# A change to a kernel

A Trainium2 kernel in Tile. Each change is traced through the code before it is run; then its result is given, and at the end why.

## The inputs

From the reference program:

~~~python
D_MODEL = 1024
BATCH = 1
SEQ = 512
DEPTH = 2
GRID_W = 64
CTX_LEN = 256
N_MIXERS = 4
HEAD_DIM = 64
GQA_HEADS = 16
GQA_KV_HEADS = 4
CONV_WIDTH = 31
DIFF_HEADS = 8
DIFF_V_DIM = 2 * HEAD_DIM
SWA_HEADS = 16
SWA_KV_HEADS = 4
WINDOW = 128
Q_BLOCK = 128
D_FF = 4 * D_MODEL
ROPE_THETA = 10000.0
EPS = 1e-6
NEG_INF = -1e30
kernel_name = 'hybrid_interleaved_dit_prefix_trunk'
_drawn_inputs = setup_inputs
def setup_inputs(seed: int = 0) -> dict:
    key = jax.random.key(seed)
    ks = iter(jax.random.split(key, 48))
    D = D_MODEL
    def nrm(shape, scale):
        return jax.random.normal(next(ks), shape, jnp.float32) * scale
    def gain(shape):
        return 1.0 + nrm(shape, 0.02)
    nA, nB, nC, nD = (_n_layers_of(m) for m in range(N_MIXERS))
    gqa_w = (GQA_HEADS + 2 * GQA_KV_HEADS) * HEAD_DIM
    swa_w = (SWA_HEADS + 2 * SWA_KV_HEADS) * HEAD_DIM
    return {
        'x': nrm((BATCH, SEQ, D), 1.0),
        'c': nrm((BATCH, D), 1.0),
        'ctx': nrm((BATCH, CTX_LEN, D), 1.0),
        'c_ctx': nrm((D,), 1.0),
        'norm1_g': gain((DEPTH, D)),
        'norm2_g': gain((DEPTH, D)),
        'mod_w': nrm((DEPTH, D, 6 * D), 0.5 * D ** -0.5),
        'mod_b': nrm((DEPTH, 6 * D), 0.02),
        'mlp_up': nrm((DEPTH, D, D_FF), D ** -0.5),
        'mlp_down': nrm((DEPTH, D_FF, D), D_FF ** -0.5),
        'gqa_w_qkv': nrm((nA, D, gqa_w), D ** -0.5),
        'gqa_q_g': gain((nA, HEAD_DIM)),
        'gqa_k_g': gain((nA, HEAD_DIM)),
        'gqa_w_o': nrm((nA, GQA_HEADS * HEAD_DIM, D), (GQA_HEADS * HEAD_DIM) ** -0.5),
        'conv_w_pw1': nrm((nB, D, 2 * D), D ** -0.5),
        'conv_b_pw1': nrm((nB, 2 * D), 0.02),
        'conv_w_dw': nrm((nB, CONV_WIDTH, D), CONV_WIDTH ** -0.5),
        'conv_b_dw': nrm((nB, D), 0.02),
        'conv_ln_g': gain((nB, D)),
        'conv_ln_b': nrm((nB, D), 0.02),
        'conv_w_pw2': nrm((nB, D, D), D ** -0.5),
        'conv_b_pw2': nrm((nB, D), 0.02),
        'diff_w_qkv': nrm((nC, D, 3 * DIFF_HEADS * DIFF_V_DIM), D ** -0.5),
        'diff_q_g': gain((nC, HEAD_DIM)),
        'diff_k_g': gain((nC, HEAD_DIM)),
        'diff_lam_q1': nrm((nC, HEAD_DIM), 0.1),
        'diff_lam_k1': nrm((nC, HEAD_DIM), 0.1),
        'diff_lam_q2': nrm((nC, HEAD_DIM), 0.1),
        'diff_lam_k2': nrm((nC, HEAD_DIM), 0.1),
        'diff_subln_g': gain((nC, DIFF_V_DIM)),
        'diff_w_o': nrm((nC, DIFF_HEADS * DIFF_V_DIM, D), (DIFF_HEADS * DIFF_V_DIM) ** -0.5),
        'swa_w_qkv': nrm((nD, D, swa_w), D ** -0.5),
        'swa_q_g': gain((nD, HEAD_DIM)),
        'swa_k_g': gain((nD, HEAD_DIM)),
        'swa_sink': nrm((nD, SWA_HEADS), 0.5),
        'swa_w_o': nrm((nD, SWA_HEADS * HEAD_DIM, D), (SWA_HEADS * HEAD_DIM) ** -0.5),
    }
def setup_inputs(seed=0):
    import zlib
    import numpy as np
    out = dict(_drawn_inputs(seed))
    spreads = {}
    factors = {'ctx': 5.129,
     'norm1_g': 8.0,
     'norm2_g': 4.345,
     'gqa_q_g': 8.0,
     'gqa_k_g': 8.0,
     'conv_b_pw1': 64.0,
     'conv_b_dw': 64.0,
     'conv_ln_g': 64.0,
     'conv_ln_b': 64.0,
     'conv_b_pw2': 64.0}
    for name, (base, spread) in spreads.items():
        noise = np.random.default_rng([zlib.crc32(name.encode()), seed]).standard_normal(out[name].shape)
        drawn = base * np.exp(spread * noise) if base else spread * noise
        out[name] = jnp.asarray(drawn.astype(out[name].dtype))
    for name, factor in factors.items():
        out[name] = (out[name] * factor).astype(out[name].dtype)
    return out
~~~

## The kernel

This version passes the check below. Parts that the changes do not touch are left out, as marked.

~~~python
from contextlib import ExitStack
import numpy as np
import concourse.bass as bass
import concourse.tile as tile
from concourse import mybir
from concourse._compat import with_exitstack
F32 = mybir.dt.float32
F32R = mybir.dt.float32r
AF = mybir.ActivationFunctionType
ALU = mybir.AluOpType
AX = mybir.AxisListType
PSUM = bass.MemoryType.PSUM
P = 128
D = 1024
NT = D // P
SEQ = 512
CTX = 256
DFF = 4096
HD = 64
NH = 16
NKV = 4
NKEY = CTX + SEQ
NKT = NKEY // P
TAPS = 31
PAD = TAPS // 2
EPS = 1e-6
NPH = 4
NGRP = D * NPH // P
NBLK = 9
NU = 16
NSPLIT = 0
PAR = [("cc", 16), ("b01", 16), ("modb", 96), ("n1g", 16), ("n2g", 16), ("bpw1", 16), ("bdw", 8), ("lng", 8), ("lnb", 8), ("bpw2", 8)]
POFF = {}
_o = 0
for _n, _w in PAR:
    POFF[_n] = (_o, _w)
    _o += _w
NPAR = _o
HS = [slice(0, 256), slice(256, 512)]
CST = [("ident", P), ("sel", 2), ("cos", 4 * 32), ("sin", 4 * 32), ("qg", HD), ("kg", HD), ("i32", 32)]
COFF = {}
# ... lines 42 to 45 left out
NCST = _o
@with_exitstack
def trunk(ctx: ExitStack, tc: tile.TileContext, par, cst, xT, cT, modp, modt, wqkv, wo, up, down, pw1, wtoe, pw2, out):
    nc = tc.nc
    pers = ctx.enter_context(tc.tile_pool(name="pers", bufs=1))
    wraw = ctx.enter_context(tc.tile_pool(name="wraw", bufs=2))
    whl = ctx.enter_context(tc.tile_pool(name="whl", bufs=4))
    sm = ctx.enter_context(tc.tile_pool(name="sm", bufs=4))
    tp = ctx.enter_context(tc.tile_pool(name="tp", bufs=1))
    def tmp(n=512, dt=F32):
        return tp.tile([P, n], dt, tag="t", name="t", bufs=6)
    ps = ctx.enter_context(tc.tile_pool(name="ps", bufs=1, space=PSUM))
    rr = [0]
    def mm_bank():
        i = rr[0] % 5
        rr[0] += 1
        if i < 3:
            return ps.tile([P, 512], F32, tag="mm", name="mm", bufs=3)
        return ps.tile([P, 512], F32, tag="pv", name="pv", bufs=2)
    def ms_bank():
        return ps.tile([P, 512], F32, tag="ms", name="ms", bufs=1)
    par_t = pers.tile([P, NPAR], F32, name="par_t")
    nc.sync.dma_start(par_t, par)
    def pcol(name, i=0, n=1):
        o, _ = POFF[name]
        return par_t[:, o + i:o + i + n]
    cst_t = pers.tile([P, NCST], F32, name="cst_t")
    nc.sync.dma_start(cst_t, cst)
    ident = cst_t[:, 0:P]
    sel = cst_t[0:4, P:P + 2]
    ones = pers.tile([P, P], F32, name="ones")
    nc.vector.memset(ones, 1.0)
    inv_d = pers.tile([P, P], F32, name="inv_d")
    nc.vector.memset(inv_d, 1.0 / D)
    ones_r = pers.tile([P, P], F32R, name="ones_r")
    nc.scalar.copy(ones_r, ones)
    def act_set(name):
        tc.keep_in_program_order(nc.scalar.preload_act_table_set(name))
    sil = pers.tile([P, NT, 2], F32, name="sil")
    sil4 = pers.tile([P, NT * 4 + 96], F32R, name="sil4")
# ... lines 86 to 90 left out
    sbc = pers.tile([P, D], F32, name="sbc")
    for i in range(2):
        dg = tmp()
        nc.vector.tensor_tensor(out=dg.rearrange("p (k q) -> p k q", k=4), in0=ident.unsqueeze(1).to_broadcast([P, 4, P]),
                                in1=sil[:, 4 * i:4 * i + 4, 0:1].to_broadcast([P, 4, P]), op=ALU.mult)
        sb = ps.tile([P, 512], F32, tag="mm", name="mm", bufs=3)
        nc.tensor.matmul(sb, lhsT=ones, rhs=dg, start=True, stop=True)
        nc.scalar.copy(sbc[:, i * 512:(i + 1) * 512], sb)
    act_set("natural_log_exp_and_others")
    hh = [pers.tile([P, SEQ], F32R, name=f"hh{j}") for j in range(NT)]
    hl = [pers.tile([P, SEQ], F32R, name=f"hl{j}") for j in range(NT)]
    def split(raw):
        res = []
        for i in range(2):
            hi = whl.tile([P, 1024], F32R, tag="whi", name="whi")
            lo = whl.tile([P, 1024], F32R, tag="wlo", name="wlo")
            r = raw[:, i * 1024:(i + 1) * 1024]
            nc.scalar.copy(hi, r)
            nc.vector.tensor_tensor(out=lo, in0=r, in1=hi.bitcast(F32), op=ALU.subtract)
            res.append((hi, lo))
        def at(o, n):
            hi, lo = res[o // 1024]
            o %= 1024
            return hi[:, o:o + n], lo[:, o:o + n]
        return at
    wlist = []
    for c in (2, 0, 1):
        for h in range(2):
            wlist.append(wqkv[c, h])
    for i in range(4):
        wlist.append(wo[i])
    def mlp_order():
        seq = [("u", 0), ("u", 1)]
        for g in range(8):
            seq.append(("d", g))
            if g + 2 < 8:
                seq.append(("u", g + 2))
        return seq
    def mlp_w(l):
        for kind, g in mlp_order():
            for i in range(2):
                wlist.append(up[l, 2 * g + i] if kind == "u" else down[l, g, i])
    mlp_w(0)
    for i in range(8):
        wlist.append(pw1[i])
    for i in range(4):
        wlist.append(pw2[i])
    mlp_w(1)
    wready = []
    wpos = [0]
    def w_fetch():
        if wpos[0] < len(wlist):
            raw = wraw.tile([P, 2048], F32, tag="raw", name="raw")
            nc.sync.dma_start(raw, wlist[wpos[0]])
            wpos[0] += 1
            wready.append(split(raw))
    def w_next(ahead=1):
        while len(wready) < 1 + ahead and wpos[0] < len(wlist):
            w_fetch()
        return wready.pop(0)
    def rsqrt_small(v, n):
        s = sm.tile([P, 8], F32, tag="s1", name="s1")
        nc.scalar.activation(s[:, :n], v, AF.Ln)
        r0 = sm.tile([P, 8], F32, tag="s2", name="s2")
        nc.scalar.activation(r0[:, :n], s[:, :n], AF.Exp, scale=-0.5)
        t = sm.tile([P, 8], F32, tag="s3", name="s3")
        nc.vector.tensor_tensor(out=t[:, :n], in0=r0[:, :n], in1=r0[:, :n], op=ALU.mult)
        nc.vector.scalar_tensor_tensor(out=t[:, :n], in0=t[:, :n], scalar=-0.5, in1=v, op0=ALU.mult, op1=ALU.mult)
        r = sm.tile([P, 8], F32, tag="s4", name="s4")
        nc.vector.scalar_tensor_tensor(out=r[:, :n], in0=t[:, :n], scalar=1.5, in1=r0[:, :n], op0=ALU.add, op1=ALU.mult)
        return r
    def rstd_bcast(sqs, st, rb):
        nt = sum(q.shape[1] for q in sqs) // P
        i = 0
        for q in sqs:
            for t in range(q.shape[1] // P):
                nc.tensor.matmul(st[:, i:i + 1], lhsT=q[:, t * P:(t + 1) * P], rhs=inv_d[:, 0:1], start=True, stop=True)
                i += 1
        v = sm.tile([P, 8], F32, tag="s0", name="s0")
        nc.vector.tensor_scalar(out=v[:, :nt], in0=st[:, :nt], scalar1=EPS, scalar2=None, op0=ALU.add)
        r = rsqrt_small(v[:, :nt], nt)
        dg = tmp()
        nc.vector.tensor_tensor(
            out=dg[:, :nt * P].rearrange("p (t q) -> p t q", t=nt),
            in0=ident.unsqueeze(1).to_broadcast([P, nt, P]),
            in1=r[:, :nt].unsqueeze(2).to_broadcast([P, nt, P]), op=ALU.mult)
        nc.tensor.matmul(rb, lhsT=ones, rhs=dg[:, :nt * P], start=True, stop=True)
    class SqAcc:
        def __init__(self, eng):
            self.t = [None, None]
            self.eng = eng
        def add(self, src, hf):
            s = tmp(256)
            nc.scalar.activation(s, src, AF.Square)
            if self.t[hf] is None:
                self.t[hf] = pers.tile([P, 256], F32, tag="sqa", name="sqa", bufs=4)
                self.eng.tensor_copy(self.t[hf], s)
            else:
                self.eng.tensor_tensor(out=self.t[hf], in0=self.t[hf], in1=s, op=ALU.add)
    def norm_half(sq, hf, A, B):
        if hf == 0:
            norm_half.sn = ps.tile([P, 2, 512], F32, tag="sn", name="sn", bufs=1)
        rb = norm_half.sn[:, hf, 0:256]
        rstd_bcast([sq.t[hf]], norm_half.sn[:, hf, 256:258], rb)
        for j in range(NT):
            modulate(x[j][:, HS[hf]], rb, A(j), B(j), hh[j][:, HS[hf]], hl[j][:, HS[hf]], 256)
    def pair_gemm(evac, after):
        ws = [w_next(1), w_next(1)]
        accs = [mm_bank() for _ in range(4)]
        for hf in range(2):
            hs = HS[hf]
            for k in range(NT):
                for i in range(4):
                    passes(accs[i][:, hs], *ws[i // 2](k * 256 + i % 2 * P, P), hh[k][:, hs], hl[k][:, hs],
                           k == 0, k == NT - 1)
            if evac is not None:
                for i in range(4):
                    evac(i, hf, accs[i][:, hs])
            if after is not None:
                after(hf)
        return accs
    def modulate(src, rb, A, B, hi, lo, n):
        t = tmp()
        nc.vector.scalar_tensor_tensor(out=t[:, :n], in0=src, scalar=A, in1=rb[:, :n], op0=ALU.mult, op1=ALU.mult)
        nc.scalar.activation(hi, t[:, :n], AF.Identity, bias=B)
        nc.vector.scalar_tensor_tensor(out=lo, in0=t[:, :n], scalar=B, in1=hi.bitcast(F32), op0=ALU.add, op1=ALU.subtract)
    def passes(acc, ahi, alo, bhi, blo, first, last):
        nc.tensor.matmul(acc, lhsT=ahi, rhs=bhi, start=first, stop=False)
        nc.tensor.matmul(acc, lhsT=ahi, rhs=blo, start=False, stop=False)
        nc.tensor.matmul(acc, lhsT=alo, rhs=bhi, start=False, stop=last)
    mcol = pers.tile([P, 12, NT], F32, name="mcol")
    gcol = pers.tile([P, 12, NT], F32, name="gcol")
    modi = {}
    def mod_slot(l, v):
        return l * 6 + v
    mod_raw = []
    def mod_fetch():
        if len(mod_raw) + mod_pos[0] < len(mod_units):
            idx, b, i = mod_units[mod_pos[0] + len(mod_raw)]
            raw = wraw.tile([P, 1024], F32, tag="mraw", name="mraw", bufs=2)
            nc.sync.dma_start(raw, modt[idx, b, :, i * 1024:(i + 1) * 1024])
            mod_raw.append(raw)
    def mod_unit(raw, idx, b, i, pool):
# ... lines 234 to 244 left out
        part = sm.tile([P, 4], F32, tag="mp", name="mp")
# ... lines 246 to 253 left out
    def mod_final(l, v):
        s = mod_slot(l, v)
        mb = pcol("modb", l * 48 + v * 8, 8)
        nc.vector.tensor_tensor(out=mcol[:, s], in0=mcol[:, s], in1=mb, op=ALU.add)
        if v in (1, 4):
            g = pcol("n1g" if v == 1 else "n2g", l * 8, 8)
            nc.vector.scalar_tensor_tensor(out=gcol[:, s], in0=mcol[:, s], scalar=1.0, in1=g, op0=ALU.add, op1=ALU.mult)
    MODV = [(0, 2), (0, 3), (0, 4), (0, 5)] + [(1, v) for v in range(6)]
    mod_units = [(i, b, h) for i in range(10) for b in range(4) for h in range(2)]
    mod_pos = [0]
    def mod_run(k, pool=None):
        for _ in range(k):
            if mod_pos[0] < len(mod_units):
                while len(mod_raw) < 2 and len(mod_raw) + mod_pos[0] < len(mod_units):
                    mod_fetch()
                u = mod_units[mod_pos[0]]
                mod_pos[0] += 1
                mod_unit(mod_raw.pop(0), *u, pool)
                mod_fetch()
    def col(l, v, j):
        return mcol[:, mod_slot(l, v), j:j + 1]
    def acol(l, v, j):
        return gcol[:, mod_slot(l, v), j:j + 1]
    def relu2(mp, at, key, acc):
        r = tmp()
        nc.scalar.activation(r, acc, AF.Relu)
        ah = mp.tile([P, SEQ], F32R, tag="ah", name="ah", bufs=10)
        al = mp.tile([P, SEQ], F32R, tag="al", name="al", bufs=10)
        nc.scalar.activation(ah, r, AF.Square)
        a = tmp()
        nc.vector.tensor_tensor(out=a, in0=acc, in1=r, op=ALU.mult)
        nc.vector.tensor_tensor(out=al, in0=a, in1=ah.bitcast(F32), op=ALU.subtract)
        at[key] = (ah, al)
    def mlp(l, after):
        final = after is None
        sq = SqAcc(nc.vector)
        with tc.tile_pool(name=f"mlp{l}", bufs=1) as mp:
# ... lines 291 to 333 left out
    with ExitStack() as st0:
        ap = st0.enter_context(tc.tile_pool(name="ap", bufs=1))
        def mod_load(b):
            res = []
            for v in range(2):
                src = modp[b * 2 + v]
                if b == 2:
                    t = wraw.tile([P, 2048], F32, tag="raw", name="raw")
                    nc.sync.dma_start(t, src)
                    res.append([t[:, 0:1024], t[:, 1024:2048]])
                else:
                    pair = [ap.tile([P, 1024], F32, tag="q4", name="mraw0", bufs=4) for _ in range(2)]
# ... lines 346 to 349 left out
        def matvec(b, v, pair, pr):
            for q in range(4):
                raw = pair[q // 2][:, q % 2 * 512:(q % 2 + 1) * 512]
                hi = ap.tile([P, 512], F32R, tag="u", name="mhi", bufs=NU)
                lo = ap.tile([P, 512], F32R, tag="u", name="mlo", bufs=NU)
# ... lines 355 to 362 left out
        ab = pers.tile([P, 4, 2, 2, 2], F32, name="ab")
# ... lines 364 to 378 left out
        sn0 = ps.tile([P, 2, 512], F32, tag="sn", name="sn", bufs=1)
# ... lines 380 to 383 left out
        for i in range(4):
            t = ap.tile([P, 2 * CTX], F32, tag="u", name="cx", bufs=NU)
# ... lines 386 to 389 left out
        m0 = mod_load(0)
        wkv = [w_next(0), w_next(0)]
        x0 = []
        for j in range(NT):
            t = ap.tile([P, SEQ], F32, tag="kk", name="x0", bufs=8)
            nc.sync.dma_start(t, xT[:, j])
            x0.append(t)
        m1 = mod_load(1)
        m2 = mod_load(2)
        m3 = mod_load(3)
        mod_block(0, m0)
        for j in range(NT):
            for hf in range(2):
                sqx.add(x0[j][:, HS[hf]], hf)
        rbc_s = ap.tile([P, CTX], F32, name="rbc_s")
        rbx_s = ap.tile([P, SEQ], F32, tag="vt", name="rbx_s")
        rbc = mm_bank()
        rstd_bcast([sqc.t[0]], col_bank[:, 0:2], rbc[:, 0:CTX])
        nc.scalar.copy(rbc_s, rbc[:, 0:CTX])
        rbx = mm_bank()
        rstd_bcast(sqx.t, col_bank[:, 2:6], rbx)
        nc.scalar.copy(rbx_s, rbx)
        tq = ap.tile([P, 4, 2, HD], F32, name="tq")
        tk = ap.tile([P, 4, 2, HD], F32, name="tk")
        for t_, gname in ((tk, "kg"), (tq, "qg")):
            go = COFF[gname][0]
            for ci, cn in enumerate(("cos", "sin")):
                co = COFF[cn][0]
                for hf in range(2):
                    nc.gpsimd.tensor_tensor(
                        out=t_[:, :, ci, hf * 32:(hf + 1) * 32],
                        in0=cst_t[:, co:co + 128].rearrange("p (t d) -> p t d", t=4),
                        in1=cst_t[:, go + hf * 32:go + (hf + 1) * 32].unsqueeze(1).to_broadcast([P, 4, 32]),
                        op=ALU.mult)
        kg = cst_t[:, COFF["kg"][0]:COFF["kg"][0] + HD]
        hc = [None] * NT
        kv_acc = []
        for b in range(4):
            if b:
                mod_block(b, (m0, m1, m2, m3)[b])
            for j in (2 * b, 2 * b + 1):
                t = ap.tile([P, 2, CTX], F32R, tag="u", name="hc", bufs=NU)
                modulate(cx[j], rbc_s, ab[:, b, 0, j % 2, 1:2], ab[:, b, 1, j % 2, 1:2], t[:, 0], t[:, 1], CTX)
                hc[j] = t
                modulate(x0[j], rbx_s, ab[:, b, 0, j % 2, 0:1], ab[:, b, 1, j % 2, 0:1], hh[j], hl[j], SEQ)
            if b == 0:
                kv_acc = [mm_bank() for _ in range(5)] + [sn0[:, 0]]
            for t in range(NKT):
                for j in (2 * b, 2 * b + 1):
                    w1, w2 = wkv[j // 4](j % 4 * 512, 512)
                    if t < 2:
                        a, c = hc[j][:, 0, t * P:(t + 1) * P], hc[j][:, 1, t * P:(t + 1) * P]
                    else:
                        a, c = hh[j][:, (t - 2) * P:(t - 1) * P], hl[j][:, (t - 2) * P:(t - 1) * P]
                    nc.tensor.matmul(kv_acc[t], lhsT=a, rhs=w1, start=j == 0, stop=False)
                    nc.tensor.matmul(kv_acc[t], lhsT=a, rhs=w2, start=False, stop=False)
                    nc.tensor.matmul(kv_acc[t], lhsT=c, rhs=w1, start=False, stop=j == NT - 1)
        NF = NKT - NSPLIT
        def vview(t):
            return t.rearrange("p t (a b d) -> p t a b d", a=2, b=3)
        vt = ap.tile([P, NF, 6 * HD], F32, tag="vt", name="vt")
        nc.gpsimd.memset(vview(vt)[:, :, :, 1, :], 1.0)
        if NSPLIT:
            vh = ap.tile([P, NSPLIT, 6 * HD], F32R, name="vh")
            vl = ap.tile([P, NSPLIT, 6 * HD], F32R, name="vl")
            nc.gpsimd.memset(vview(vh)[:, :, :, 1, :].bitcast(F32), 1.0)
            nc.gpsimd.memset(vview(vl)[:, :, :, 1, :].bitcast(F32), 0.0)
        knat = [ap.tile([P, NKV, HD], F32, name=f"knat{t}") for t in range(NKT)]
        qnat = [ap.tile([P, NH * HD], F32, tag="q4", name="qnat", bufs=4).rearrange("p (h d) -> p h d", d=HD) for t in range(4)]
        k1 = [ap.tile([P, NKEY], F32R, tag="kk", name=f"k1_{i}", bufs=8) for i in range(NKV)]
        k2 = [ap.tile([P, NKEY], F32R, tag="kk", name=f"k2_{i}", bufs=8) for i in range(NKV)]
        def head_rstd(acc, nh):
            s = tmp()
            nc.scalar.activation(s[:, :nh * HD], acc[:, :nh * HD], AF.Square)
            ss = sm.tile([P, 8], F32, tag="s0", name="s0")
            nc.vector.tensor_reduce(out=ss[:, :nh], in_=s[:, :nh * HD].rearrange("p (h d) -> p h d", d=HD),
                                    op=ALU.add, axis=AX.X)
            nc.vector.tensor_scalar(out=ss[:, :nh], in0=ss[:, :nh], scalar1=1.0 / HD, scalar2=EPS,
                                    op0=ALU.mult, op1=ALU.add)
            return rsqrt_small(ss[:, :nh], nh)
        def rope(acc, nh, tab, dst):
            n = nh * HD
            raw = tmp()
            nc.scalar.copy(raw[:, :n], acc[:, :n])
            m = []
            for ci, (eng, src) in enumerate(((nc.vector, acc), (nc.gpsimd, raw))):
                t = raw if ci else tmp()
                tv = t[:, :n].rearrange("p (h d) -> p h d", d=HD)
                eng.tensor_tensor(out=tv, in0=src[:, :n].rearrange("p (h d) -> p h d", d=HD),
                                  in1=tab[:, ci].unsqueeze(1).to_broadcast([P, nh, HD]), op=ALU.mult)
                m.append(tv)
            nc.vector.tensor_tensor(out=dst[:, :, 0:32], in0=m[0][:, :, 0:32], in1=m[1][:, :, 32:64], op=ALU.subtract)
            nc.vector.tensor_tensor(out=dst[:, :, 32:64], in0=m[1][:, :, 0:32], in1=m[0][:, :, 32:64], op=ALU.add)
        def scale_heads(dst, r, nh):
            return nc.gpsimd.tensor_tensor(out=dst, in0=dst, in1=r[:, :nh].unsqueeze(2).to_broadcast([P, nh, HD]), op=ALU.mult)
        def qkv_gemm(acc, hi_of, lo_of, ws):
            for half in range(2):
                for kk in range(4):
                    k = half * 4 + kk
                    w1, w2 = ws[half](kk * 512, 512)
                    nc.tensor.matmul(acc, lhsT=hi_of(k), rhs=w1, start=k == 0, stop=False)
                    nc.tensor.matmul(acc, lhsT=hi_of(k), rhs=w2, start=False, stop=False)
                    nc.tensor.matmul(acc, lhsT=lo_of(k), rhs=w1, start=False, stop=k == NT - 1)
        for t in range(NKT):
            acc = kv_acc[t]
            r = head_rstd(acc, NKV)
            if t < 2:
                nc.vector.tensor_tensor(out=knat[t], in0=acc[:, :256].rearrange("p (h d) -> p h d", d=HD),
                                        in1=kg.unsqueeze(1).to_broadcast([P, NKV, HD]), op=ALU.mult)
            else:
                rope(acc, NKV, tk[:, t - 2], knat[t])
            scale_heads(knat[t], r, NKV)
            vv = acc[:, 256:512].rearrange("p (a b d) -> p a b d", a=2, b=2)
            if t < NF:
                nc.scalar.copy(vview(vt)[:, t, :, 0::2, :], vv)
            else:
                for a in range(2):
                    h_, l_ = vview(vh)[:, t - NF, a, 0::2, :], vview(vl)[:, t - NF, a, 0::2, :]
                    nc.scalar.copy(h_, vv[:, a])
                    nc.vector.tensor_tensor(out=l_, in0=vv[:, a], in1=h_.bitcast(F32), op=ALU.subtract)
        def k_prep():
            for pr in range(2):
                tps = ps.tile([P, 2, 512], F32, tag="sn", name="sn", bufs=1)
                for t in range(NKT):
                    nc.tensor.transpose(out=tps[:, t // 4, (t % 4) * P:(t % 4 + 1) * P],
                                        in_=knat[t][:, 2 * pr:2 * pr + 2, :].rearrange("p h d -> p (h d)"),
                                        identity=ident)
                tv = tps.rearrange("p a b -> p (a b)")
                for e in range(2):
                    kv = 2 * pr + e
                    src = tv[e * HD:(e + 1) * HD, :NKEY]
                    nc.scalar.copy(k1[kv][0:HD], src)
                    nc.scalar.copy(k1[kv][HD:2 * HD], src)
                    nc.vector.tensor_tensor(out=k2[kv][0:HD], in0=src, in1=k1[kv][0:HD].bitcast(F32), op=ALU.subtract)
                    nc.vector.memset(k2[kv][HD:HD + 2].bitcast(F32), 1.0)
        qs = {}
        nmx = {}
        def q_prep(pr):
            tps = ms_bank()
            for tt in range(4):
                nc.tensor.transpose(out=tps[:, tt * P:(tt + 1) * P],
                                    in_=qnat[tt][:, 2 * pr:2 * pr + 2, :].rearrange("p h d -> p (h d)"),
                                    identity=ident)
            for e in range(2):
                q1 = ap.tile([P, SEQ], F32R, tag="u", name="q1", bufs=NU)
                q2 = ap.tile([P, SEQ], F32R, tag="u", name="q2", bufs=NU)
                src = tps[e * HD:(e + 1) * HD]
                nc.scalar.copy(q1[0:HD], src)
                nc.scalar.copy(q2[0:HD], src)
                nc.vector.tensor_tensor(out=q1[HD:2 * HD], in0=src, in1=q2[0:HD].bitcast(F32), op=ALU.subtract)
                qs[2 * pr + e] = (q1, q2)
        def row_max(h, tt):
            q1, _ = qs[h]
            kv = h // 4
            if tt == 0:
                nmx[h] = sm.tile([P, 4], F32, tag="nm", name="nm")
            sn = ps.tile([P, 2, 512], F32, tag="sn", name="sn", bufs=1)
            for b in range(2):
                nc.tensor.matmul(sn[:, b, :384], lhsT=q1[:, tt * P:(tt + 1) * P], rhs=k1[kv][:, b * 384:(b + 1) * 384],
                                 start=True, stop=True)
            nc.vector.tensor_reduce(out=nmx[h][:, tt:tt + 1], in_=sn[:, :, :384], op=ALU.max, axis=AX.XY, negate=True)
        def max_diag(h):
            nm = nmx.pop(h)
            dg = tmp(512, F32R)
            nc.vector.tensor_tensor(
                out=dg.rearrange("p (t q) -> p t q", t=4), in0=ident.unsqueeze(1).to_broadcast([P, 4, P]),
                in1=nm.unsqueeze(2).to_broadcast([P, 4, P]), op=ALU.mult)
            return dg
        def max_row(h, dg):
            mb = ms_bank()
            nc.tensor.matmul(mb, lhsT=ones_r, rhs=dg, start=True, stop=True)
            nc.scalar.copy(qs[h][1][HD:HD + 1], mb[HD:HD + 1])
        def scores(h, t):
            q1, q2 = qs[h]
            kv = h // 4
            s = ps.tile([P, 512], F32, tag="mm", name="mm", bufs=3)
            nc.tensor.matmul(s, lhsT=k1[kv][:, t * P:(t + 1) * P], rhs=q1, start=True, stop=False)
            nc.tensor.matmul(s, lhsT=k2[kv][0:HD + 1, t * P:(t + 1) * P], rhs=q2[0:HD + 1], start=False, stop=True)
            p_ = ap.tile([P, SEQ], F32, tag="u", name="pp", bufs=NU)
            nc.scalar.activation(p_, s, AF.Exp, scale=1.0 / 8.0)
            if t < NF:
                return p_
            ph = ap.tile([P, SEQ], F32R, tag="u", name="ph", bufs=NU)
            nc.scalar.activation(ph, s, AF.Exp, scale=1.0 / 8.0)
            pl = ap.tile([P, SEQ], F32R, tag="u", name="pl", bufs=NU)
            nc.vector.tensor_tensor(out=pl, in0=p_, in1=ph.bitcast(F32), op=ALU.subtract)
            return ph, pl
        def weigh(h, t, pv, p_):
            kv = h // 4
            i = (kv // 2 * 3 + kv % 2) * HD
            if t < NF:
                nc.tensor.matmul(pv, lhsT=vt[:, t, i:i + P], rhs=p_, start=t == 0, stop=t == NKT - 1)
            else:
                passes(pv, vh[:, t - NF, i:i + P], vl[:, t - NF, i:i + P], *p_, t == 0, t == NKT - 1)
        opair = {}
        def finish(h, pv):
            qs.pop(h)
            e = h % 2
            if e == 0:
                opair[0] = [ap.tile([P, SEQ], F32, tag="u", name="n", bufs=NU) for n in ("dn", "ou")]
            dn, ou = opair[0]
            oo = h // 4 % 2 * HD
            od = HD - oo
            nc.scalar.copy(dn[e * HD:(e + 1) * HD], pv[od:od + HD])
            nc.scalar.copy(ou[e * HD:(e + 1) * HD], pv[oo:oo + HD])
            if e == 1:
                j = h // 2
                rd = ap.tile([P, SEQ], F32, tag="u", name="rd", bufs=NU)
                nc.scalar.activation(rd, dn, AF.Ln)
                nc.scalar.activation(rd, rd, AF.Exp, scale=-1.0)
                nc.vector.tensor_tensor(out=dn, in0=dn, in1=rd, op=ALU.mult)
                nc.vector.scalar_tensor_tensor(out=rd, in0=dn, scalar=-2.0, in1=rd, op0=ALU.add, op1=ALU.mult)
                nc.vector.scalar_tensor_tensor(out=ou, in0=ou, scalar=-1.0, in1=rd, op0=ALU.mult, op1=ALU.mult)
                nc.scalar.copy(hh[j], ou)
                return nc.vector.tensor_tensor(out=hl[j], in0=ou, in1=hh[j].bitcast(F32), op=ALU.subtract)
        for c in range(2):
            ws = [w_next(), w_next()]
            for tt in range(4):
                acc = mm_bank()
                qkv_gemm(acc, lambda k: hh[k][:, tt * P:(tt + 1) * P], lambda k: hl[k][:, tt * P:(tt + 1) * P], ws)
                r = head_rstd(acc, 8)
                dst = qnat[tt][:, c * 8:(c + 1) * 8]
                rope(acc, 8, tq[:, tt], dst)
                last_scale = scale_heads(dst, r, 8)
                if c == 1 and tt == 0:
                    k_prep()
                    q_prep(0)
                if c == 1 and tt == 1:
                    for t in range(4):
                        row_max(0, t)
                    max_row(0, max_diag(0))
        mparts = tmp(384)
        for h in range(NH):
            nxt = h + 1 < NH
            pv = ps.tile([P, 512], F32, tag="pv", name="pv", bufs=2)
            last = None
            dg = None
            for t in range(NKT):
                p_ = scores(h, t)
                if nxt and t < 4:
                    row_max(h + 1, t)
                if nxt and t == 3:
                    dg = max_diag(h + 1)
                if h % 2 == 0 and h + 2 < NH and t == 4:
                    q_prep(h // 2 + 1)
                if last is not None:
                    weigh(h, t - 1, pv, last)
                last = p_
            if nxt:
                max_row(h + 1, dg)
            weigh(h, NKT - 1, pv, last)
            fin = finish(h, pv)
            with tc.issue_after(last_scale.ins):
                mod_run(2 if h < 9 else 1 if h < 15 else 0, mparts)
        with tc.issue_after(fin.ins):
            for i in range(3):
                l, v = MODV[i]
                nc.vector.tensor_reduce(out=mcol[:, mod_slot(l, v)],
                                        in_=mparts[:, i * 128:(i + 1) * 128].rearrange("p (n q) -> p n q", q=16),
                                        op=ALU.add, axis=AX.X)
                mod_final(l, v)
    def proj_residual(l, v, after):
        sq = SqAcc(nc.vector)
        for half in range(2):
            def evac(i, hf, acc):
                j = half * 4 + i
                hs = HS[hf]
                nc.vector.scalar_tensor_tensor(out=x[j][:, hs], in0=acc, scalar=col(l, v, j), in1=x[j][:, hs],
                                               op0=ALU.mult, op1=ALU.add)
                sq.add(x[j][:, hs], hf)
            pair_gemm(evac, (lambda hf: after(sq, hf)) if half else None)
    def norm_mlp(l):
        return lambda sq, hf: norm_half(sq, hf, lambda j: acol(l, 4, j), lambda j: col(l, 3, j))
    def norm_conv(sq, hf):
        norm_half(sq, hf, lambda j: acol(1, 1, j), lambda j: col(1, 0, j))
    xp = ctx.enter_context(tc.tile_pool(name="xp", bufs=1))
    x = [xp.tile([P, SEQ], F32, name=f"x{j}") for j in range(NT)]
# ... lines 667 to 669 left out
    mlp(0, norm_conv)
    mod_run(80)
    with ExitStack() as st1:
        cp = st1.enter_context(tc.tile_pool(name="cp", bufs=1))
        act_set("sigmoid_and_others")
        gb = sm.tile([P, 8], F32, tag="gb", name="gb", bufs=1)
        nc.vector.tensor_tensor(out=gb, in0=mcol[:, mod_slot(1, 2)], in1=pcol("bpw2", 0, 8), op=ALU.mult)
        wt = cp.tile([P, NGRP, NBLK * NPH], F32, name="wt")
        nc.sync.dma_start(wt, wtoe)
        z = []
        us = []
        zsum = cp.tile([P, SEQ], F32, name="zsum")
        cb = cp.tile([P, SEQ], F32, name="cb")
        qs = cp.tile([P, SEQ], F32, name="qs")
        ds_ = cp.tile([P, SEQ], F32, name="ds_")
        inv_h = cp.tile([P, P], F32, name="inv_h")
        nc.gpsimd.memset(inv_h, 2.0 / D)
        i32 = cst_t[:, COFF["i32"][0]:COFF["i32"][0] + 32]
        def conv(j):
            u = us[j]
            cv = ps.tile([P, 512], F32, tag="pv", name="pv", bufs=2)
            zj = cp.tile([P, SEQ], F32, name=f"z{j}")
            for gq in range(4):
                tz = cp.tile([P, NBLK, P], F32, tag="tz", name="tz", bufs=5)
                nc.vector.tensor_tensor(
                    out=tz.rearrange("p b (s c) -> p (b s) c", s=NPH),
                    in0=i32.unsqueeze(1).to_broadcast([P, NBLK * NPH, 32]),
                    in1=wt[:, j * 4 + gq].unsqueeze(2).to_broadcast([P, NBLK * NPH, 32]), op=ALU.mult)
                for b in range(NBLK):
                    nc.tensor.matmul(cv[:, gq * P:(gq + 1) * P], lhsT=tz[:, b], rhs=u[:, gq, b:b + P],
                                     start=b == 0, stop=b == NBLK - 1)
            for s in range(NPH):
# ... lines 702 to 719 left out
        def center(j):
            for hf in range(2):
                hs = HS[hf]
                nc.vector.tensor_tensor(out=z[j][:, hs], in0=z[j][:, hs], in1=cb[:, hs], op=ALU.subtract)
                s = tmp(256)
                nc.scalar.activation(s, z[j][:, hs], AF.Square)
                if j == 0:
                    nc.vector.tensor_copy(qs[:, hs], s)
                    nc.vector.tensor_copy(ds_[:, hs], z[j][:, hs])
                else:
                    nc.vector.tensor_tensor(out=qs[:, hs], in0=qs[:, hs], in1=s, op=ALU.add)
                    nc.vector.tensor_tensor(out=ds_[:, hs], in0=ds_[:, hs], in1=z[j][:, hs], op=ALU.add)
        for j in range(NT):
# ... lines 733 to 744 left out
            u = cp.tile([P, 4, P + 8], F32, tag="u", name="u", bufs=3)
# ... lines 746 to 759 left out
        mv = ps.tile([P, 2, 512], F32, tag="sn", name="sn", bufs=1)
        md, eq = mv[:, 0], mv[:, 1]
        rs = [None, None]
        for hf in range(2):
# ... lines 764 to 768 left out
            var = cp.tile([P, 256], F32, name=f"var{hf}")
            nc.vector.scalar_tensor_tensor(out=var, in0=eq[:, hs], scalar=EPS, in1=m2, op0=ALU.add, op1=ALU.subtract)
            r0 = cp.tile([P, 256], F32, name=f"r0_{hf}")
# ... lines 772 to 793 left out
def _layout(inp):
    f = np.float32
    a = {k: np.asarray(v) for k, v in inp.items()}
    def cols(v):
        return np.ascontiguousarray(v.reshape(-1, P).T)
    par = np.zeros((P, NPAR), f)
    def put(name, v):
        o, w = POFF[name]
        par[:, o:o + w] = v
# ... lines 803 to 817 left out
    cst[:4, P:P + 2] = np.tile(np.eye(2, dtype=f), (2, 1))
    rows = SEQ // 64
    row = np.repeat(np.arange(rows, dtype=f), 64)
    col = np.tile(np.arange(64, dtype=f), rows)
# ... lines 822 to 829 left out
    def fm(v):
        return np.ascontiguousarray(v.T.reshape(NT, P, -1).transpose(1, 0, 2))
    def ktile(w, n):
        kt = w.shape[0] // P
        return w.reshape(kt, P, -1, n).transpose(2, 1, 0, 3).reshape(-1, P, kt * n)
# ... lines 835 to 845 left out
    dn = a["mlp_down"].reshape(2, 8, 4, P, 2, 512).transpose(0, 1, 4, 3, 2, 5).reshape(2, 8, 2, P, 2048)
    w1 = a["conv_w_pw1"][0].reshape(NT, P, 2, NT, P).transpose(3, 1, 0, 2, 4).reshape(NT, P, 2048)
    cst[:, COFF["i32"][0]:] = np.tile(np.eye(32, dtype=f), (NPH, 1))
# ... lines 849 to 864 left out
_ORDER = ["par", "cst", "xT", "cT", "modp", "modt", "wqkv", "wo", "up", "down", "pw1", "wtoe", "pw2"]
def kernel(**inputs):
# ... lines 867 to 871 left out
    for name in _ORDER:
        v = lay[name]
        arrays[f"in_{name}_dram"] = v
        args.append(nc.dram_tensor(f"in_{name}_dram", v.shape, mybir.dt.from_np(v.dtype), kind="ExternalInput").ap())
    args.append(nc.dram_tensor("out_0_dram", (P, NT, SEQ), F32, kind="ExternalOutput").ap())
# ... lines 877 to 882 left out
~~~

## The check

Each version is built for the chip and then run in the instruction-level simulator with its race detector on. The run must end, and the outputs must be finite and agree with the reference within bounds. A version can fail by a data race, a semaphore race, a deadlock, NaN or inf, wrong values, a read of memory that it has not written, or a refusal by the build. The simulator fills memory that was never written with NaN and refuses most reads of bytes that still belong to an earlier tile. Tile gives a tile its slot at its first write; tiles of one tag take their slots in the order in which the code first writes them, while other ready work may be reordered; a deadlock over slots is found when the kernel is built.

## Change 1, to the kernel above

~~~diff
--- before.py
+++ after.py
@@ -28,7 +28,8 @@
 NGRP = D * NPH // P
 NBLK = 9
 NU = 16
-NSPLIT = 0
+SPLIT = (1, 3, 5)
+FULL = [t for t in range(NKT) if t not in SPLIT]
 PAR = [("cc", 16), ("b01", 16), ("modb", 96), ("n1g", 16), ("n2g", 16), ("bpw1", 16), ("bdw", 8), ("lng", 8), ("lnb", 8), ("bpw2", 8)]
 POFF = {}
 _o = 0
@@ -148,6 +149,9 @@
         while len(wready) < 1 + ahead and wpos[0] < len(wlist):
             w_fetch()
         return wready.pop(0)
+    def w_prefetch(n):
+        while len(wready) < n and wpos[0] < len(wlist):
+            w_fetch()
     def rsqrt_small(v, n):
         s = sm.tile([P, 8], F32, tag="s1", name="s1")
         nc.scalar.activation(s[:, :n], v, AF.Ln)
@@ -444,17 +448,19 @@
                     nc.tensor.matmul(kv_acc[t], lhsT=a, rhs=w1, start=j == 0, stop=False)
                     nc.tensor.matmul(kv_acc[t], lhsT=a, rhs=w2, start=False, stop=False)
                     nc.tensor.matmul(kv_acc[t], lhsT=c, rhs=w1, start=False, stop=j == NT - 1)
-        NF = NKT - NSPLIT
         def vview(t):
             return t.rearrange("p t (a b d) -> p t a b d", a=2, b=3)
-        vt = ap.tile([P, NF, 6 * HD], F32, tag="vt", name="vt")
+        vt = ap.tile([P, len(FULL), 6 * HD], F32, tag="vt", name="vt")
         nc.gpsimd.memset(vview(vt)[:, :, :, 1, :], 1.0)
-        if NSPLIT:
-            vh = ap.tile([P, NSPLIT, 6 * HD], F32R, name="vh")
-            vl = ap.tile([P, NSPLIT, 6 * HD], F32R, name="vl")
+        if SPLIT:
+            vh = ap.tile([P, len(SPLIT), 6 * HD], F32R, name="vh")
+            vl = ap.tile([P, len(SPLIT), 6 * HD], F32R, name="vl")
             nc.gpsimd.memset(vview(vh)[:, :, :, 1, :].bitcast(F32), 1.0)
             nc.gpsimd.memset(vview(vl)[:, :, :, 1, :].bitcast(F32), 0.0)
-        knat = [ap.tile([P, NKV, HD], F32, name=f"knat{t}") for t in range(NKT)]
+        knat = []
+        for t in range(NKT // 2):
+            kt2 = ap.tile([P, 2, NKV, HD], F32, tag="u", name="knat", bufs=NU)
+            knat += [kt2[:, 0], kt2[:, 1]]
         qnat = [ap.tile([P, NH * HD], F32, tag="q4", name="qnat", bufs=4).rearrange("p (h d) -> p h d", d=HD) for t in range(4)]
         k1 = [ap.tile([P, NKEY], F32R, tag="kk", name=f"k1_{i}", bufs=8) for i in range(NKV)]
         k2 = [ap.tile([P, NKEY], F32R, tag="kk", name=f"k2_{i}", bufs=8) for i in range(NKV)]
@@ -500,11 +506,11 @@
                 rope(acc, NKV, tk[:, t - 2], knat[t])
             scale_heads(knat[t], r, NKV)
             vv = acc[:, 256:512].rearrange("p (a b d) -> p a b d", a=2, b=2)
-            if t < NF:
-                nc.scalar.copy(vview(vt)[:, t, :, 0::2, :], vv)
+            if t in FULL:
+                nc.scalar.copy(vview(vt)[:, FULL.index(t), :, 0::2, :], vv)
             else:
                 for a in range(2):
-                    h_, l_ = vview(vh)[:, t - NF, a, 0::2, :], vview(vl)[:, t - NF, a, 0::2, :]
+                    h_, l_ = (vview(w)[:, SPLIT.index(t), a, 0::2, :] for w in (vh, vl))
                     nc.scalar.copy(h_, vv[:, a])
                     nc.vector.tensor_tensor(out=l_, in0=vv[:, a], in1=h_.bitcast(F32), op=ALU.subtract)
         def k_prep():
@@ -524,6 +530,7 @@
                     nc.vector.memset(k2[kv][HD:HD + 2].bitcast(F32), 1.0)
         qs = {}
         nmx = {}
+        dgs = {}
         def q_prep(pr):
             tps = ms_bank()
             for tt in range(4):
@@ -559,49 +566,6 @@
             mb = ms_bank()
             nc.tensor.matmul(mb, lhsT=ones_r, rhs=dg, start=True, stop=True)
             nc.scalar.copy(qs[h][1][HD:HD + 1], mb[HD:HD + 1])
-        def scores(h, t):
-            q1, q2 = qs[h]
-            kv = h // 4
-            s = ps.tile([P, 512], F32, tag="mm", name="mm", bufs=3)
-            nc.tensor.matmul(s, lhsT=k1[kv][:, t * P:(t + 1) * P], rhs=q1, start=True, stop=False)
-            nc.tensor.matmul(s, lhsT=k2[kv][0:HD + 1, t * P:(t + 1) * P], rhs=q2[0:HD + 1], start=False, stop=True)
-            p_ = ap.tile([P, SEQ], F32, tag="u", name="pp", bufs=NU)
-            nc.scalar.activation(p_, s, AF.Exp, scale=1.0 / 8.0)
-            if t < NF:
-                return p_
-            ph = ap.tile([P, SEQ], F32R, tag="u", name="ph", bufs=NU)
-            nc.scalar.activation(ph, s, AF.Exp, scale=1.0 / 8.0)
-            pl = ap.tile([P, SEQ], F32R, tag="u", name="pl", bufs=NU)
-            nc.vector.tensor_tensor(out=pl, in0=p_, in1=ph.bitcast(F32), op=ALU.subtract)
-            return ph, pl
-        def weigh(h, t, pv, p_):
-            kv = h // 4
-            i = (kv // 2 * 3 + kv % 2) * HD
-            if t < NF:
-                nc.tensor.matmul(pv, lhsT=vt[:, t, i:i + P], rhs=p_, start=t == 0, stop=t == NKT - 1)
-            else:
-                passes(pv, vh[:, t - NF, i:i + P], vl[:, t - NF, i:i + P], *p_, t == 0, t == NKT - 1)
-        opair = {}
-        def finish(h, pv):
-            qs.pop(h)
-            e = h % 2
-            if e == 0:
-                opair[0] = [ap.tile([P, SEQ], F32, tag="u", name="n", bufs=NU) for n in ("dn", "ou")]
-            dn, ou = opair[0]
-            oo = h // 4 % 2 * HD
-            od = HD - oo
-            nc.scalar.copy(dn[e * HD:(e + 1) * HD], pv[od:od + HD])
-            nc.scalar.copy(ou[e * HD:(e + 1) * HD], pv[oo:oo + HD])
-            if e == 1:
-                j = h // 2
-                rd = ap.tile([P, SEQ], F32, tag="u", name="rd", bufs=NU)
-                nc.scalar.activation(rd, dn, AF.Ln)
-                nc.scalar.activation(rd, rd, AF.Exp, scale=-1.0)
-                nc.vector.tensor_tensor(out=dn, in0=dn, in1=rd, op=ALU.mult)
-                nc.vector.scalar_tensor_tensor(out=rd, in0=dn, scalar=-2.0, in1=rd, op0=ALU.add, op1=ALU.mult)
-                nc.vector.scalar_tensor_tensor(out=ou, in0=ou, scalar=-1.0, in1=rd, op0=ALU.mult, op1=ALU.mult)
-                nc.scalar.copy(hh[j], ou)
-                return nc.vector.tensor_tensor(out=hl[j], in0=ou, in1=hh[j].bitcast(F32), op=ALU.subtract)
         for c in range(2):
             ws = [w_next(), w_next()]
             for tt in range(4):
@@ -615,33 +579,103 @@
                     k_prep()
                     q_prep(0)
                 if c == 1 and tt == 1:
-                    for t in range(4):
-                        row_max(0, t)
-                    max_row(0, max_diag(0))
+                    for h in range(2):
+                        for t in range(4):
+                            row_max(h, t)
+                        max_row(h, max_diag(h))
+        def scores(h, t):
+            q1, q2 = qs[h]
+            kv = h // 4
+            s = ps.tile([P, 512], F32, tag="mm", name="mm", bufs=3)
+            nc.tensor.matmul(s, lhsT=k1[kv][:, t * P:(t + 1) * P], rhs=q1, start=True, stop=False)
+            nc.tensor.matmul(s, lhsT=k2[kv][0:HD + 1, t * P:(t + 1) * P], rhs=q2[0:HD + 1], start=False, stop=True)
+            p_ = ap.tile([P, SEQ], F32, tag="u", name="pp", bufs=NU)
+            nc.scalar.activation(p_, s, AF.Exp, scale=1.0 / 8.0)
+            if t not in SPLIT:
+                return p_, None
+            hl_ = whl.tile([P, 1024], F32R, tag="whi" if t % 2 else "wlo", name="phl")
+            nc.scalar.activation(hl_[:, 0:512], s, AF.Exp, scale=1.0 / 8.0)
+            return p_, hl_
+        def split_p(p_, hl_):
+            if hl_ is not None:
+                nc.vector.tensor_tensor(out=hl_[:, 512:1024], in0=p_, in1=hl_[:, 0:512].bitcast(F32), op=ALU.subtract)
+        def weigh(h, t, pv, p_, hl_):
+            kv = h // 4
+            i = (kv // 2 * 3 + kv % 2) * HD
+            if hl_ is None:
+                f = FULL.index(t)
+                nc.tensor.matmul(pv, lhsT=vt[:, f, i:i + P], rhs=p_, start=t == 0, stop=t == NKT - 1)
+            else:
+                f = SPLIT.index(t)
+                passes(pv, vh[:, f, i:i + P], vl[:, f, i:i + P], hl_[:, 0:512], hl_[:, 512:1024], t == 0, t == NKT - 1)
+        opair = {}
+        tasks = {}
+        def later(g, fn):
+            tasks.setdefault(g, []).append(fn)
+        def finish(g, h, pv):
+            qs.pop(h)
+            e = h % 2
+            if e == 0:
+                opair[0] = [ap.tile([P, SEQ], F32, tag="u", name=n, bufs=NU) for n in ("dn", "ou")]
+            dn, ou = opair[0]
+            oo = h // 4 % 2 * HD
+            od = HD - oo
+            nc.scalar.copy(dn[e * HD:(e + 1) * HD], pv[od:od + HD])
+            nc.scalar.copy(ou[e * HD:(e + 1) * HD], pv[oo:oo + HD])
+            if e == 1:
+                j = h // 2
+                rd = ap.tile([P, SEQ], F32, tag="u", name="rd", bufs=NU)
+                def recip():
+                    nc.scalar.activation(rd, dn, AF.Ln)
+                    nc.scalar.activation(rd, rd, AF.Exp, scale=-1.0)
+                def newton():
+                    nc.vector.tensor_tensor(out=dn, in0=dn, in1=rd, op=ALU.mult)
+                    nc.vector.scalar_tensor_tensor(out=rd, in0=dn, scalar=-2.0, in1=rd, op0=ALU.add, op1=ALU.mult)
+                def scale():
+                    nc.vector.scalar_tensor_tensor(out=ou, in0=ou, scalar=-1.0, in1=rd, op0=ALU.mult, op1=ALU.mult)
+                def hi():
+                    nc.scalar.copy(hh[j], ou)
+                def lo():
+                    fin[0] = nc.vector.tensor_tensor(out=hl[j], in0=ou, in1=hh[j].bitcast(F32), op=ALU.subtract)
+                last = h == NH - 1
+                for k, fn in enumerate((recip, newton, scale, hi, lo)):
+                    later(g if last else g + 1 + k, fn)
+        fin = [None]
         mparts = tmp(384)
-        for h in range(NH):
-            nxt = h + 1 < NH
-            pv = ps.tile([P, 512], F32, tag="pv", name="pv", bufs=2)
-            last = None
-            dg = None
-            for t in range(NKT):
-                p_ = scores(h, t)
-                if nxt and t < 4:
-                    row_max(h + 1, t)
-                if nxt and t == 3:
-                    dg = max_diag(h + 1)
-                if h % 2 == 0 and h + 2 < NH and t == 4:
-                    q_prep(h // 2 + 1)
-                if last is not None:
-                    weigh(h, t - 1, pv, last)
-                last = p_
-            if nxt:
-                max_row(h + 1, dg)
-            weigh(h, NKT - 1, pv, last)
-            fin = finish(h, pv)
-            with tc.issue_after(last_scale.ins):
-                mod_run(2 if h < 9 else 1 if h < 15 else 0, mparts)
-        with tc.issue_after(fin.ins):
+        pend = {}
+        pvs = {}
+        with tc.manual_schedule(engines={mybir.EngineType.PE, mybir.EngineType.Activation, mybir.EngineType.DVE}):
+            for g in range(NH * NKT + 3):
+                h, t = divmod(g, NKT)
+                if h < NH:
+                    if t == 0:
+                        pvs[h] = ps.tile([P, 512], F32, tag="pv", name="pv", bufs=2)
+                    pend[g] = scores(h, t)
+                ah, ai = divmod(g + 8, NKT)
+                if 2 <= ah < NH:
+                    if ai < 4:
+                        row_max(ah, ai)
+                    elif ai == 4:
+                        dgs[ah] = max_diag(ah)
+                    else:
+                        max_row(ah, dgs.pop(ah))
+                if h < NH:
+                    split_p(*pend[g])
+                if g >= 2 and g - 2 < NH * NKT:
+                    wh, wt_ = divmod(g - 2, NKT)
+                    weigh(wh, wt_, pvs[wh], *pend.pop(g - 2))
+                    if wt_ == NKT - 1:
+                        later(g + 1, lambda g=g, wh=wh: finish(g + 1, wh, pvs.pop(wh)))
+                if (g + 11) % 12 == 0 and (g + 11) // 12 < NH // 2:
+                    q_prep((g + 11) // 12)
+                while tasks.get(g):
+                    tasks[g].pop(0)()
+                if t == 2 and h < NH:
+                    with tc.issue_after(last_scale.ins):
+                        mod_run(2 if h < 9 else 1 if h < 15 else 0, mparts)
+                if g == NH * NKT - 12:
+                    w_prefetch(2)
+        with tc.issue_after(fin[0].ins):
             for i in range(3):
                 l, v = MODV[i]
                 nc.vector.tensor_reduce(out=mcol[:, mod_slot(l, v)],
~~~

### Trace

1. The hunks, in order.
 - Constants: `NSPLIT` gives way to `SPLIT = (1, 3, 5)` and `FULL`.
 - `w_prefetch(n)` is new. It reaches `w_fetch`, so it touches tags `raw`, `whi`, `wlo`.
 - V storage: `vt` shrinks to 3 blocks, and `vh`, `vl` are allocated with 3 blocks each.
 - `knat`: three double tiles under tag `u` (16 slots) replace six own tiles.
 - V fill: indices now come through `FULL.index` and `SPLIT.index`.
 - `dgs` is new; the old `scores`, `weigh`, `finish` are removed.
 - Pre-loop: row maxima for heads 0 and 1.
 - New `scores` puts the split halves of P in `whl.tile(... tag="whi" if t % 2 else "wlo")`; `split_p`, `weigh`, `finish` and `tasks` are new.
 - Main loop: one flat `g` from 0 to 98 under `manual_schedule`, with `w_prefetch(2)` at `g == NH * NKT - 12`.

2. Constants. NKEY = 768, so NKT = 6, and it is defined above `SPLIT`. FULL = [0, 2, 4]. Every t is in exactly one list.

3. Space. `vh` and `vl` add 2 × 3 × 384 × 4 = 9216 bytes. `vt` falls from 9216 to 4608, with `rbx_s` (2048) sharing its tag. The knat tiles free 6 × 1024 = 6144. The net is 1536 bytes less, so space closes.

4. Is every column of `vh` and `vl` written? The view is a=2, b=3, d=64. The memsets write b=1, and the copies write b=0 and 2 through `0::2` for a=0 and 1. For head 4, i = 64, and 64:192 lies inside 384. All columns are written before `weigh`. The gpsimd memsets target SBUF, which is legal.

5. Tag `u`. A kt2 tile is 2 × 4 × 64 × 4 = 2048 bytes, equal to the slot. In the loop, `q_prep(p)` runs at g = 12p − 11: g=1 gives heads 2 and 3, g=13 heads 4 and 5, g=73 heads 14 and 15. At g=13 the scores of heads 0 and 1 have ended (g=11), so eight q tiles live. Add three `pp` (scored at g, weighed at g+2), and `dn`, `ou`, `rd`. For heads 0/1, dn is written at g=8 and the last task is at g=19, while the next dn comes at g=20. The sum is 14 of 16, so this closes.

6. Maxima. Head 2 has row_max at g = 4..7, max_diag at 8, max_row at 9; its scores begin at 12. Head 15: 82..85, 86, 87, with scores at 90. Heads 0 and 1 come before the loop, after `q_prep(0)` has made both. Row 64 of q2 is therefore written before it is read.

7. Does the task list lose the last pair? For wh=15, wt_=5, g=97, so finish is queued at 98, the last trip. There `last` is true and the five functions join `tasks[98]` while the `while` still runs. `fin[0]` is set. For head 1, weigh ends at g=13, finish runs at 14, and the tasks at 15..19 run in the order recip, newton, scale, hi, lo. Nothing is lost.

8. `pv` has 2 slots. pvs[1] is first written by weigh at g=8, and head 0's copies run at g=8 also. Head 2's first write is at g=14, after head 0 has been read. This closes.

9. Tag `whi` has 4 slots (`whl` bufs=4, with no override in `split` or in `scores`). Which weights hold them when the loop starts?
 - `wkv = [w_next(0), w_next(0)]` leaves `wready` empty.
 - c=0: the first `w_next(1)` fetches two and pops one; the second fetches one and pops one. Item 4 (c=1, first half) remains.
 - c=1: the same pattern fetches item 5, then item 6, which is `wo[0]`. `wready` = [wo0].
 Each `split` makes two `whi` and two `wlo` tiles. So wo0 holds 2 of 4 `whi` slots from here until `proj_residual`, its only reader.

10. Do the P tiles fit beside wo0? All of t = 1, 3, 5 are odd, so all three choose `whi`. The g=1 tile is read by weigh at g=3; the g=3 tile is written just before that, making two live; the g=5 tile comes after the release. At most two live, so 2 + 2 = 4. It fits with no slot over, and trips g=0..83 run.

11. Now g = 96 − 12 = 84 (h=14, t=0). `w_prefetch(2)` sees len(wready) = 1 < 2 and fetches `wo[1]`. `nc.scalar.copy(hi, r)` first writes two more `whi` tiles. They can take their slots once weigh of g=83 (t=5, done at g=85) has read its tile. Holders are then wo0: 2, wo1: 2, with none free.

12. At g=85 (t=1), `scores` asks for another `whi` tile; the code writes it after wo1's. At best one wo1 tile waits for the g=83 tile, whose weigh is in trip 85 after `scores(14, 1)` in PE order. The ACT queue under the manual order already has wo1's second copy before the g=85 Exp. In any case the g=85 tile needs a fifth slot.

13. Could a slot come free from wo0 early? Its first hi tile covers k = 0..3, and those `hh` are ready by then. Its readers in `pair_gemm` write `accs` from `mm_bank`, tags `mm` and `pv`. Those tiles are first written after the tiles of the same tags that the code writes earlier, among them the scores banks of g=86..95 and pvs[15]. The bank `s` of g=85 is released only after `nc.scalar.activation(hl_[:, 0:512], s, ...)`, which is the blocked write. With three `mm` banks the scores cannot reach g=95. Tiles covering k = 4..7 also need hh[7], from head 15. No release precedes the wait.

14. Could unseen lines change the count? Should an omitted line fetch extra weights, `wready` would hold at least two and the four slots would be full sooner. `w_next(1)` leaves at least one in every case.

15. Remaining: `mod_unit` is partly left out and is not judged. `split_p` reads SBUF on the Vector engine, and the three passes read float32r halves that ACT and DVE wrote; both are legal.

16. Weighing. Value, space and `u` questions close. The `whi` tag needs five tiles where it has four, from g=84/85 on, in a cycle: P tile of g=85 → release of wo0/wo1 → output projection → banks and hh[7] of heads 14 and 15 → P tile of g=85. It holds on every schedule and should be found as a slot deadlock when the kernel is built.

Verdict before the run: it deadlocks (chance of passing: 4 in 100).

### Result

The version deadlocked.

~~~text
DeadlockException: Deadlock detected!
Tile mraw_3969 (needed by I-3970, InstDMACopy from kernel.py::235) is waiting for a slot of tag 'mraw' (without tag= or offset=, a tile's tag is its name) of pool 'wraw' (bufs=2); all of that tag's slots are held by mraw_2889, mraw_2985.
Tile phl_2957 (needed by I-2958, InstActivation from kernel.py::597) is waiting for a slot of tag 'whi' of pool 'whl' (bufs=4); all of that tag's slots are held by whi_1220, whi_1224, whi_2944, whi_2948.
Tile raw_3373 (needed by I-3374, InstDMACopy from kernel.py::145) is waiting for a slot of tag 'raw' (without tag= or offset=, a tile's tag is its name) of pool 'wraw' (bufs=2); all of that tag's slots are held by raw_3123, raw_3363.
If the tiles on a line above must be live at the same time, raise bufs= for their tag or give some of them another tag.
  line 911, in kernel: with tile.TileContext(nc) as tc:
~~~

## Trying a fix

Steps 11 and 12 found it: whi_1220 and whi_1224 are `wo[0]`, whi_2944 and whi_2948 are `wo[1]`, and phl_2957 is the fifth tile. The raw and mraw waits likely follow from it. The prefetch must come after the last split P tile is weighed.

~~~diff
--- before.py
+++ after.py
@@ -674,5 +674,5 @@
                     with tc.issue_after(last_scale.ins):
                         mod_run(2 if h < 9 else 1 if h < 15 else 0, mparts)
-                if g == NH * NKT - 12:
+                if g == NH * NKT + 1:
                     w_prefetch(2)
         with tc.issue_after(fin[0].ins):
~~~

The last P tile is written at g=95 and weighed at g=97, before the moved prefetch in that trip. Two `whi` slots are then free beside `wo[0]`, no P tile follows, and space and `wlo` counts stay unchanged. `finish` of head 15 still runs at 98, behind copies that wait only for a load. The remaining risk is a second fault in trips 85 to 98, or wrong values that the deadlock hid. Chance of passing: 85 in 100.

The patched version passed the check.

The pass confirms that moving the prefetch clears the deadlock; the patched version was not run on a chip. It cures the fault: in the manual order the split copies of `wo[1]` move from trip 84 to trip 97. "The prefetch must come after" is too strong: more `whi` slots, given space, would also do, and by the count so would a prefetch in trip 95 after the last P tile's write, since a `wo[1]` tile can wait for that tile's weighing. "wait only for a load" is false: one copy also waits for the g=95 tile's weighing. The tag expression still never alternates.

## Why change 1 failed

The rule comes from the slot counts in the code: for one tag, weights that are read only after a loop, by work that depends on the loop's tiles still to be written, must leave the slots that those tiles need, because no trip of the loop can release those weights. Before the change `whl` held only weight tiles, and `scores` took its tiles from `u`, so a weight fetched early could not take a slot that a score needed.

On a chip. The build stops while the instructions are being ordered, so no program exists and nothing reaches a chip.

The trace in hindsight. The trace's verdict and cause were right; steps 9, 10, 12 and 13 decided it. Step 11 is false in "They can take their slots once weigh of g=83": at g=84 only the g=83 tile and two `wo[0]` tiles are live, so in the order of the trips one slot is free already and only the second `wo[1]` tile waits for the g=83 tile. Step 12 corrects this, and the message settles that both `wo[1]` tiles got slots. Step 9's sole reader `proj_residual` rests on a call in left-out lines. Step 14 is false in "would hold at least two": one extra weight fetched before c=0 is absorbed by `w_next(1)`, which then fetches one fewer, and `wready` still ends with one. The pass of the patched version bears out that the prefetch's place, with the P tiles' tag left as it was, decided the deadlock.

To carry over. When a change lends a weight pool's slots to tiles made inside a loop and also prefetches weights that are read only after that loop, add, for each tag, the slots held by every weight already fetched and by the prefetch, and see what is left for the loop's tiles that are still to be written after it. Room for their peak is enough, and no room at all is a deadlock when the readers of those weights depend on the loop's tiles still to be written, as in step 13. Evaluate the tag expression for the actual indices, since `t % 2` over (1, 3, 5) never alternates.
